# A change to a kernel

A Trainium2 kernel in Tile. Each change is traced through the code before it is run; then its result is given, and at the end why.

## The inputs

From the reference program:

~~~python
D_MODEL = 1024
BATCH = 1
SEQ = 256
DEPTH = 1
PLE_DIM = 256
EPS = 1e-6
SSD_HEADS = 16
SSD_HEAD_DIM = 64
SSD_INNER = SSD_HEADS * SSD_HEAD_DIM
SSD_GROUPS = 2
SSD_STATE = 64
SSD_CONV = 4
SSD_CHUNK = 128
SSD_CONV_CH = SSD_INNER + 2 * SSD_GROUPS * SSD_STATE
ATT_HEADS = 16
ATT_HEAD_DIM = 64
ATT_INNER = ATT_HEADS * ATT_HEAD_DIM
MOBA_BLOCK = 256
MOBA_TOPK = 3
MOBA_QCHUNK = 16
ROPE_THETA = 10000.0
IN_SPLITS = (SSD_INNER, SSD_CONV_CH, SSD_HEADS, ATT_INNER, ATT_INNER, ATT_INNER, D_MODEL, D_MODEL)
IN_WIDTH = 7440
N_GROUPS = 4
EXPERTS_PER_GROUP = 8
TOPK_IN_GROUP = 2
D_EXPERT = 256
kernel_name = "hybrid_ssd_moba_hiermoe_block"
~~~

The reference program's inputs, by name, type and shape:

~~~text
x: float32 [1, 256, 1024]
p: float32 [1, 1, 256, 256]
positions: int32 [1, 256]
attn_norm_w: float32 [1, 1024]
w_in: float32 [1, 1024, 7440]
conv_w: float32 [1, 4, 1280]
conv_b: float32 [1, 1280]
dt_bias: float32 [1, 16]
a_log: float32 [1, 16]
d_skip: float32 [1, 16]
ssd_norm_w: float32 [1, 1024]
w_ssd_out: float32 [1, 1024, 1024]
w_attn_out: float32 [1, 1024, 1024]
w_out: float32 [1, 1024, 1024]
moe_norm_w: float32 [1, 1024]
w_router_group: float32 [1, 1024, 4]
b_router_group: float32 [1, 4]
w_router_expert: float32 [1, 1024, 32]
b_router_expert: float32 [1, 32]
w_exp_gate: float32 [1, 4, 8, 1024, 256]
w_exp_up: float32 [1, 4, 8, 1024, 256]
w_exp_down: float32 [1, 4, 8, 256, 1024]
ple_norm_w: float32 [1, 1024]
w_ple: float32 [1, 256, 1024]
w_ple_gate: float32 [1, 1024, 1024]
final_norm_w: float32 [1024]
~~~

## The kernel

This version passes the check below. Parts that the changes do not touch are left out, as marked.

~~~python
from collections import deque
import numpy as np
import concourse.bass as bass
import concourse.tile as tile
from concourse import mybir
from concourse.bass import ds
F32 = mybir.dt.float32
F32R = mybir.dt.float32r
BF16 = mybir.dt.bfloat16
I32 = mybir.dt.int32
U32 = mybir.dt.uint32
AF = mybir.ActivationFunctionType
OP = mybir.AluOpType
AX = mybir.AxisListType
ET = mybir.EngineType
PSUM = bass.MemoryType.PSUM
DRAM = bass.MemoryType.DRAM
P = 128
D = 1024
S = 256
NT = S // P
NK = D // P
NE = 32
CAP = 32
PREFETCH = {171: 5, 100: 2, 170: 1, 130: 3, 108: 1, 155: 5}
SPLIT_AHEAD = 2
# ... lines 27 to 37 stand in the diff
MAXOV = 16
EPS = 1e-6
NPAGE = 24
NQUART = 4
BIG = -1.0e30
MAGIC = 12582912.0
IN_CHUNKS = (
# ... lines 45 to 47 left out
    + [("z0", 0, 512), ("z1", 512, 512)]
    + [("gs0", 5392, 512), ("gs1", 5904, 512), ("ga0", 6416, 512), ("ga1", 6928, 512)]
)
def columns(widths):
    at, o = {}, 0
    for n, w in widths:
        at[n] = (o, w)
# ... lines 55 to 61 stand in the diff
def two_over_pi_parts():
    from fractions import Fraction
    two_pi = Fraction("6.28318530717958647692528676655900576839433879875021164194988918461563281257241799725606965")
    r = 1 / two_pi
    parts = []
    e = -2
    for _ in range(6):
        q = Fraction(2) ** (e - 11)
        n = r // q
        parts.append(float(n * q))
        r -= n * q
        e -= 11
    return parts
def split_row_blocks(w, cols):
    out = []
    for c0, cw in cols:
# ... lines 78 to 83 stand in the diff
    half = [(0, 512), (512, 512)]
    c = np.zeros((P, CSTW), np.float32)
    ca = np.zeros((P, CSAW), np.float32)
    i = np.arange(P)
    def put(n, v):
        m, d = (CST, c) if n in CST else (EARLY, ca)
        d[:, m[n][0]:m[n][0] + m[n][1]] = v
    put("triu", i[:, None] <= i[None, :])
    put("ones", 1.0)
    put("cmask", np.where(i[None, :] <= i[:, None], 0.0, BIG))
    put("invf", 10000.0 ** (-np.arange(32) / 32))
    put("slot1", np.arange(1, 33))
    put("io32", np.arange(32))
    put("gid", np.arange(32) // 8)
    put("io16", np.arange(16))
    put("eid", i[:, None])
    put("r32", CAP * np.arange(1, 9))
# ... lines 101 to 107 stand in the diff
    ], axis=1)
    par1 = np.concatenate([
        np.concatenate([feature_cols(f("conv_w")[t]) for t in range(4)], axis=1),
        feature_cols(f("conv_b")),
        feature_cols(f("ssd_norm_w")),
        feature_cols(np.repeat(f("d_skip"), 64)),
        every(f("a_log")),
        every(f("dt_bias")),
    ], axis=1)
    wr = np.concatenate([f("w_router_group"), f("w_router_expert")], axis=1)
    return {
        "ident": np.eye(P, dtype=np.float32),
        "cst": c,
        "rank_c": np.concatenate([i[:, None] < i[None, :], np.ones((P, P))], axis=1).astype(mybir.dt.np(BF16)),
        "csa": ca,
        "par": np.ascontiguousarray(par),
        "par1": np.ascontiguousarray(par1),
        "x": np.asarray(a["x"])[0],
        "p": np.asarray(a["p"])[0, 0],
        "pos": np.ascontiguousarray(np.asarray(a["positions"])[0].reshape(NT, P).T),
        "anw": f("attn_norm_w")[None],
        "fnw": np.asarray(a["final_norm_w"])[None],
        "wr": np.ascontiguousarray(wr.reshape(NK, P, 36).transpose(1, 0, 2)),
        "w_in": split_row_blocks(f("w_in"), [(c0, cw) for _, c0, cw in IN_CHUNKS]),
        "w_so": split_row_blocks(f("w_ssd_out"), half),
        "w_ao": split_row_blocks(f("w_attn_out"), half),
# ... lines 134 to 142 stand in the diff
    with ExitStack() as ctx:
        ctx.enter_context(tc.manual_schedule(engines={ET.SP}))
        emit(ctx, tc, nc, A, out)
def emit(ctx, tc, nc, A, out):
    V, SC, PE, G, SP = nc.vector, nc.scalar, nc.tensor, nc.gpsimd, nc.sync
    kp = ctx.enter_context(tc.tile_pool(name="keep", bufs=1))
    sm = ctx.enter_context(tc.tile_pool(name="small", bufs=2))
    pgp = ctx.enter_context(tc.tile_pool(name="pages", bufs=NPAGE))
    qp = ctx.enter_context(tc.tile_pool(name="quarter", bufs=NQUART))
    psp = ctx.enter_context(tc.tile_pool(name="psum", bufs=1, space=PSUM))
    drp = ctx.enter_context(tc.tile_pool(name="dram", bufs=1, space=DRAM))
    def pg(shape, name, dt=F32):
        return pgp.tile([P] + shape, dt, tag="pg", name=name)
    def qt(shape, name, dt=F32):
        return qp.tile([P] + shape, dt, tag="qt", name=name)
    def acc(name, n=2):
        return [psp.tile([P, 512], F32, tag="acc", name=f"{name}_{i}", bufs=4) for i in range(n)]
    def ps1(shape, name, parts=P, dt=F32):
        return psp.tile([parts] + shape, dt, tag="s", name=name, bufs=2)
    def ps2(shape, name, parts=P, dt=F32):
        return psp.tile([parts] + shape, dt, tag="pt", name=name, bufs=1)
    def ps3(shape, name, parts=P):
        return psp.tile([parts] + shape, F32, tag="o", name=name, bufs=1)
    mm = lambda o, l, r, start, stop: PE.matmul(o, l, r, start=start, stop=stop, skip_group_check=True)
    def mmh(o, l, r, start, stop):
        with tc.high_priority(offset=FIRST):
            mm(o, l, r, start, stop)
# ... lines 170 to 172 left out
    par = kp.tile([P, PARW], F32, name="par")
    C = lambda n: cst[:, CST[n][0]:CST[n][0] + CST[n][1]]
    R = lambda n: par[:, PAR[n][0]:PAR[n][0] + PAR[n][1]]
    x_sb = pg([NT, D], "x_sb")
# ... lines 177 to 179 left out
    def et(shape, parts=P):
        n = int(np.prod(shape))
# ... lines 182 to 184 left out
        if len(shape) == 1:
            return a
        names = "abcd"[:len(shape)]
        return a.rearrange(f"p ({' '.join(names)}) -> p {' '.join(names)}", **dict(zip(names, shape)))
    xn = pg([NT, D], "xn")
    spread = lambda n: bass.AP(tensor=A[n].tensor, offset=A[n].offset, ap=[[0, P], [1, D]])
    ident = kp.tile([P, P], F32, name="ident")
    anb = pg([D], "anb")
    for c in range(2):
        SP.dma_start(x_sb[:, 0, 512 * c:512 * c + 512], A["x"][0:P, 512 * c:512 * c + 512])
    SP.dma_start(ident, A["ident"])
    SP.dma_start(anb, spread("anw"))
    blocks = []
    off = 0
    for n, c0, cw in IN_CHUNKS:
        for h in range(2):
            blocks.append((n, h, "w_in", off, cw))
            off += P * 4 * cw
    for src in ("w_so", "w_ao"):
        for c in range(2):
            for h in range(2):
                blocks.append((f"{src}{c}", h, src, (c * 2 + h) * P * 2048, 512))
    for h in range(2):
        for c in range(2):
            blocks.append((f"w_o{c}", h, "w_o", (c * 2 + h) * P * 2048, 512))
    raws, his, los = {}, {}, {}
    def w_load(b):
        n, h, src, off, cw = blocks[b]
# ... lines 213 to 215 left out
        for o, n in ((0, 2 * cw), (2 * cw, 2 * cw)) if b == 0 else ((0, 4 * cw),):
            SP.dma_start(tf[:, o:o + n], bass.AP(tensor=A[src].tensor, offset=A[src].offset + off + o,
                                                 ap=[[4 * cw, P], [1, n]]))
            if b == 0 and o == 0:
                SP.dma_start(x_sb[:, 1, :], A["x"][P:2 * P, :])
    def split(hi, lo, raw, pieces, scales=None):
        n = raw.shape[1]
        if scales is not None:
            for i in range(n):
                sc = scales[:, i:i + 1]
                SC.activation(hi[:, i], raw[:, i], AF.Copy, scale=sc)
                V.scalar_tensor_tensor(lo[:, i], raw[:, i], sc, hi[:, i].bitcast(F32), op0=OP.mult, op1=OP.subtract)
            return
        st = n // pieces
        for i in range(pieces):
            split_rows(hi, lo, raw, slice(i * st, (i + 1) * st))
    def split_rows(hi, lo, raw, s):
        SC.copy(hi[:, s], raw[:, s])
        V.tensor_tensor(lo[:, s], raw[:, s], hi[:, s].bitcast(F32), op=OP.subtract)
    def w_split(b):
        cw = blocks[b][4]
        his[b], los[b] = pg([4, cw], f"wh{b}", F32R), pg([4, cw], f"wl{b}", F32R)
        with tc.high_priority(offset=SPLIT_FIRST if b > 2 else 1):
            split(his[b], los[b], raws.pop(b), 2)
# ... lines 240 to 251 left out
    def rms_inv(ss, n, scale, eps, name, E=V):
        v = sm.tile([P, n], F32, name="v" + name, tag="rv")
        r = sm.tile([P, n], F32, name="r" + name, tag="rr")
        E.tensor_scalar(v, ss, scale, eps, op0=OP.mult, op1=OP.add)
# ... lines 256 to 281 left out
    def norm_transpose(t, j, between=lambda: None):
        ts_ = slice(t * P, (t + 1) * P)
        pt = ps1([4, P], f"hTp{t}{j}")
# ... lines 285 to 288 left out
        ks = slice(4 * j, 4 * j + 4)
# ... lines 290 to 293 left out
    def row_splits(b):
        his[b], los[b] = (pg([4, blocks[b][4]], f"w{i}{b}", F32R) for i in "hl")
        rows = iter(range(4))
# ... lines 297 to 303 left out
    rows = row_splits(0)
# ... lines 305 to 331 left out
        V.tensor_scalar(rd, pr, MAGIC, MAGIC, op0=OP.add, op1=OP.subtract)
        V.tensor_tensor(pr, pr, rd, op=OP.subtract)
# ... lines 334 to 336 left out
        V.tensor_scalar(r2, q, MAGIC, MAGIC, op0=OP.add, op1=OP.subtract)
        V.tensor_tensor(q, q, r2, op=OP.subtract)
# ... lines 339 to 341 left out
        for i, dst in enumerate((cs, sn)):
# ... lines 343 to 346 left out
    T = {}
# ... lines 348 to 364 left out
    def tm_chunk(b0, cw, name):
        ps = acc(name)
        order = [(h, t) for h in range(2) for t in range(NT)]
        for h, t in sorted(order, key=lambda a: a[1]) if b0 == 0 else order:
            ensure(b0 + h, 0 if b0 == 0 and t == 0 else None)
            hi, lo = his[b0 + h], los[b0 + h]
            for k4 in range(4):
# ... lines 372 to 379 left out
                if b0 == 0 and (k, t) == (3, 0):
                    rows = row_splits(1)
# ... lines 382 to 408 left out
        V.scalar_tensor_tensor(u, raw, 1.0, u, op0=OP.add, op1=OP.mult)
    def ev_bc():
        ssd_s = pg([4, 512], "ssd_s")
        T["ssd_s"] = ssd_s
        raw = ssd_s[:, 0].rearrange("p (f s) -> p f s", f=2)
# ... lines 414 to 461 left out
        SC.activation(u, ab, AF.Exp, scale=-1.0)
        V.tensor_scalar(d, u, 2.0, None, op0=OP.add)
        V.reciprocal(d, d)
        V.tensor_tensor(s, u, d, op=OP.mult)
        V.tensor_tensor(z, s, s, op=OP.mult)
# ... lines 467 to 469 left out
        V.scalar_tensor_tensor(q, q, 2.0, s, op0=OP.add, op1=OP.mult)
# ... lines 471 to 477 left out
    def ssd():
# ... lines 479 to 552 left out
        for _ in range(4):
            yield
        for i in range(0, NK, 2):
            py = ps1([2, NT, P], f"y{i}")
            for a in range(2):
                for c in range(NT):
                    for hh in range(2):
                        hd = 2 * (i + a) + hh
                        o = py[64 * hh:64 * hh + 64, a, c, :]
                        mm(o, Xdt[:, c, hd * 64:hd * 64 + 64], LT[c][:, hd, :], True, c == 0)
                    if c == 1:
                        for hh in range(2):
                            hd = 2 * (i + a) + hh
# ... lines 566 to 574 left out
    def ssd_norm():
        y, gz = T.pop("xs"), T.pop("gz")
        pss = ps2([2, NT, 64], "ssq")
        for g in range(2):
# ... lines 579 to 584 left out
            for t in range(NT):
                mm(pss[:, g, t, :], sr[:, t * P:(t + 1) * P], E_("ones")[:, 0:64], True, True)
        sc_ = sm.tile([P, 4], F32, name="ssqc", bufs=1)
        V.tensor_copy(sc_.rearrange("p (g t) -> p g t", g=2), pss[:, :, :, 0])
        inv = rms_inv(sc_, 4, 1.0 / 512, 4 * EPS, "ssd")
        for _ in range(3):
            yield
        pib = ps1([4, P], "invb")
        for j in range(4):
            PE.transpose(pib[:, j, :], inv[:, j:j + 1].to_broadcast([P, P]), ident)
        hi, lo = pg([NK, S], "yn_hi", F32R), pg([NK, S], "yn_lo", F32R)
        for f in range(NK):
# ... lines 597 to 599 left out
        for j in range(2):
            s = slice(4 * j, 4 * j + 4)
            SC.copy(hi[:, s], y[:, s])
            V.tensor_tensor(lo[:, s], y[:, s], hi[:, s].bitcast(F32), op=OP.subtract)
        T["yn_hi"], T["yn_lo"] = hi, lo
        yield
    def rope(w):
        src = T.pop(w)
        dst = pg([NK, S], f"rT{w}")
        for t in range(NT):
            xv = src[:, t, :].rearrange("p (h d) -> p h d", d=64)
            tt = pg([2, 16, 64], f"ro{w}{t}")
            t1, t2 = tt[:, 0], tt[:, 1]
            cs = trig["cs"][:, t, None, :].to_broadcast([P, 16, 64])
            V.tensor_tensor(t1, xv, cs, op=OP.mult)
            for a in range(2):
                sn = trig["sn"][:, t, None, 32 * a:32 * a + 32].to_broadcast([P, 16, 32])
# ... lines 617 to 620 left out
            for j in range(2):
                pt = ps2([4, P], f"rt{w}{t}{j}")
                for f in range(4):
                    PE.transpose(pt[:, f, :], t1f[:, (4 * j + f) * P:(4 * j + f + 1) * P], ident)
                SC.copy(dst[:, 4 * j:4 * j + 4, t * P:(t + 1) * P], pt)
                yield
        T[f"r{w}"] = dst
    cm0 = E_("cmask")
    cm1 = early[:, EARLY["zero"][0]:EARLY["zero"][0] + 256]
    def attention():
        qT, kT, v = T.pop("r0"), T.pop("r1"), T.pop(2)
        OT_hi, OT_lo = pg([NK, S], "OT_hi", F32R), pg([NK, S], "OT_lo", F32R)
        H = 16
        pexp, ptT, po = {}, {}, {}
        def scores(h):
            f, b = h // 2, slice(64 * (h % 2), 64 * (h % 2) + 64)
            s = ps1([3 * P], f"sc{h}")
            mm(s[:, 0:P], qT[b, f, 0:P], kT[b, f, 0:P], True, True)
            mm(s[:, P:3 * P], qT[b, f, P:S], kT[b, f, :], True, True)
            m = sm.tile([P, 2], F32, name=f"m{h}", tag="m", bufs=3)
            sm_ = qt([3 * P], f"sm{h}")
            V.tensor_tensor_reduce(out=sm_[:, 0:P], in0=s[:, 0:P], in1=cm0, scale=1.0, scalar=-3.0e38, op0=OP.add, op1=OP.max, accum_out=m[:, 0:1])
            V.tensor_tensor_reduce(out=sm_[:, P:], in0=s[:, P:], in1=cm1, scale=1.0, scalar=-3.0e38, op0=OP.add, op1=OP.max, accum_out=m[:, 1:2])
            nm = sm.tile([P, 2], F32, name=f"nm{h}", tag="nm", bufs=3)
            V.tensor_scalar(nm, m, -0.125, None, op0=OP.mult)
            e = qt([3 * P], f"e{h}")
            su = sm.tile([P, 2], F32, name=f"su{h}", tag="su", bufs=3)
            SC.activation(e[:, 0:P], sm_[:, 0:P], AF.Exp, scale=0.125, bias=nm[:, 0:1], accum_out=su[:, 0:1])
            SC.activation(e[:, P:], sm_[:, P:], AF.Exp, scale=0.125, bias=nm[:, 1:2], accum_out=su[:, 1:2])
# ... lines 650 to 653 left out
        def trans(h):
            e = pexp.pop(h)
            pt = ps2([3, P], f"eT{h}")
            for j in range(3):
                PE.transpose(pt[:, j, :], e[:, j * P:(j + 1) * P], ident)
            t = qt([3, P], f"eTs{h}")
            (SC.copy if h % 2 else V.tensor_copy)(t, pt)
            ptT[h] = t
        def pv(f):
            o = ps3([S], f"o{f}")
            for j in range(2):
                for hh in range(2):
# ... lines 666 to 668 left out
                    mm(o[64 * hh:64 * hh + 64, j * P:S], v[:, j, 64 * h:64 * h + 64], t[:, r[0]:r[1]], j == 0, j == 1)
            for hh in range(2):
                ptT.pop(2 * f + hh)
            SC.copy(OT_hi[:, f, :], o)
            V.tensor_tensor(OT_lo[:, f, :], o, OT_hi[:, f, :].bitcast(F32), op=OP.subtract)
        for h in range(H + 3):
            if h < H:
                scores(h)
                yield
            if 0 <= h - 1 < H:
                trans(h - 1)
                yield
            if h >= 3 and h % 2:
                pv((h - 3) // 2)
# ... lines 683 to 696 stand in the diff
        else:
# ... lines 698 to 727 stand in the diff
            while sides:
                try:
                    next(sides[0])
                    break
                except StopIteration:
                    sides.popleft()
    step_no = [0]
    PRE = PREFETCH
# ... lines 736 to 743 stand in the diff
    b = 0
    T["dtv"] = kp.tile([P, NT, 16], F32, name="dtv")
    for n, c0, cw in IN_CHUNKS:
        if n[0] == "t":
            run(tm_chunk(b, cw, "ps_" + n))
            if n == "t0":
                xn = anb = None
# ... lines 751 to 756 left out
        elif n[0] == "x":
            ev_x(int(n[1]))
            if n == "x1":
                sides.append(ssd())
        elif n[0] == "t":
# ... lines 762 to 767 left out
            if n == "t2":
                sides.append(rope(0))
            if n == "t4":
                sides.append(rope(1))
            if n == "t6":
                sides.append(attention())
# ... lines 774 to 780 left out
    for c in range(2):
        run(fm_chunk(b, 4, T["yn_hi"], T["yn_lo"], f"ps_so{c}"))
        b += 2
        for i, ps in enumerate(T.pop(f"ps_so{c}")):
            o = T["tgs"][:, 4 * c + 2 * i:4 * c + 2 * i + 2]
            V.scalar_tensor_tensor(o, o, 1.0, ps, op0=OP.add, op1=OP.mult)
    T.pop("yn_hi"), T.pop("yn_lo")
    while sides:
        step()
    mT = []
    for c in range(2):
        mT.append(pg([2, 4, S], f"mT{c}", F32R))
# ... lines 793 to 795 left out
        for i, ps in enumerate(T.pop(f"ps_ao{c}")):
            s = slice(4 * c + 2 * i, 4 * c + 2 * i + 2)
            V.scalar_tensor_tensor(ta[:, s], ta[:, s], 1.0, ps, op0=OP.add, op1=OP.mult)
            V.tensor_tensor(ta[:, s], ta[:, s], ts_[:, s], op=OP.add)
            d = mT[c][:, :, 2 * i:2 * i + 2]
            SC.copy(d[:, 0], ta[:, s])
            V.tensor_tensor(d[:, 1], ta[:, s], d[:, 0].bitcast(F32), op=OP.subtract)
    for n in ("tga", "tgs", "OT_hi", "OT_lo"):
        T.pop(n)
# ... lines 805 to 811 stand in the diff
        c = a // 512
        bb = b + 2 * h + c
        cols = slice(a - 512 * c, a - 512 * c + n)
        hi, lo = his[bb], los[bb]
        for k4 in k4s:
            k = 4 * h + k4
            o = psos[t, a][:, 0:n]
            ts_ = slice(t * P, (t + 1) * P)
            mm(o, mT[h][:, 0, k4, ts_], hi[:, k4, cols], k == 0, False)
            mm(o, mT[h][:, 0, k4, ts_], lo[:, k4, cols], False, False)
            mm(o, mT[h][:, 1, k4, ts_], hi[:, k4, cols], False, k == NK - 1)
            if k4 % 2:
                tick()
    for c in range(2):
# ... lines 826 to 829 left out
        his.pop(b + c), los.pop(b + c)
# ... lines 831 to 833 left out
    G.memset(lg[:, :, 4:8], BIG)
    mk = kp.tile([P, NT, NE], BF16, name="mk")
    comb = kp.tile([P, NT, NE], F32, name="comb")
    rk1 = kp.tile([P, NT, NE], F32, name="rk1")
    fac = kp.tile([P, NT, 2], F32, name="fac")
    nov_i = kp.tile([1, 1], I32, name="nov")
    def tn(shape, name, dt=F32, bufs=2):
        return sm.tile([P] + shape, dt, name=name, tag=name.rstrip("01"), bufs=bufs)
    half = lambda c: slice(512 * c, 512 * c + 512)
    ssm = [kp.tile([P, 2 + t], F32, name=f"ssm{t}") for t in range(NT)]
    xmT, plg, invm, top = {}, {}, {}, {}
    def x_mid(t, a, n):
        s = slice(a, a + n)
        V.scalar_tensor_tensor(x_sb[:, t, s], psos[t, a][:, 0:n], 0.5, x_sb[:, t, s],
# ... lines 848 to 858 stand in the diff
            PE.transpose(pt[:, i, :], x_sb[:, t, (k0 + i) * P:(k0 + i + 1) * P], ident)
        xT = qt([n, P], f"xmTs{t}{k0}")
        SC.copy(xT, pt)
        for i in range(n):
            xmT[t, k0 + i] = xT[:, i]
    def x_logits(t, ks):
        if ks[0] == 0:
            plg[t] = (ps2 if t else ps3)([64], f"plg{t}")
        for k in ks:
            mm(plg[t], xmT.pop((t, k)), wrw[:, k, :], k == 0, k == NK - 1)
    def x_inv(t):
        sst = tn([1], f"sst{t}")
        V.tensor_reduce(sst, ssm[t], axis=AX.X, op=OP.add)
        invm[t] = rms_inv(sst, 1, 1.0 / D, EPS, f"m{t}")
# ... lines 873 to 875 left out
    def choose(t):
        inv = invm[t]
        V.scalar_tensor_tensor(lg[:, t, 0:4], plg[t][:, 0:4], inv, R("br")[:, 0:4], op0=OP.mult, op1=OP.add)
        V.scalar_tensor_tensor(lg[:, t, 8:40], plg[t][:, 4:36], inv, R("br")[:, 4:36], op0=OP.mult, op1=OP.add)
        g8, gi = tn([8], f"g8{t}"), tn([8], f"gi{t}", U32)
        V.max(g8, lg[:, t, 0:8])
        yield
        V.max_index(gi, g8, lg[:, t, 0:8])
        yield
        el = tn([NE], f"el{t}")
        V.tensor_scalar(el, C("gid"), gi[:, 0:1], BIG, op0=OP.not_equal, op1=OP.mult)
        yield
        V.tensor_tensor(el, el, lg[:, t, 8:40], op=OP.add)
        yield
        e8, ei = tn([8], f"e8{t}"), tn([8], f"ei{t}", U32)
        V.max(e8, el)
        yield
        V.max_index(ei, e8, el)
        yield
        oh1 = tn([NE], f"oh1{t}")
        V.tensor_scalar(oh1, C("io32"), ei[:, 0:1], None, op0=OP.is_equal)
        yield
        V.scalar_tensor_tensor(mk[:, t, :], C("io32"), ei[:, 1:2], oh1, op0=OP.is_equal, op1=OP.add)
        top[t] = g8, e8, oh1, el
    def rank(t):
        prk = (ps2 if t else ps3)([NE], f"prk{t}")
        if t:
            mm(prk, onesb, mk[:, 0, :], True, False)
        mm(prk, trisb, mk[:, t, :], t == 0, True)
        V.scalar_tensor_tensor(rk1[:, t, :], prk, 1.0, mk[:, t, :], op0=OP.add, op1=OP.mult)
    def combine(t):
        g8, e8, oh1, oh2 = top[t]
        ng = tn([1], f"ng{t}")
        V.tensor_scalar(ng, g8[:, 0:1], -1.0, None, op0=OP.mult)
        d2 = tn([1], f"dd{t}")
        V.tensor_tensor(d2, e8[:, 1:2], e8[:, 0:1], op=OP.subtract)
        ge, gs = tn([4], f"ge{t}"), tn([1], f"gs{t}")
        SC.activation(ge, lg[:, t, 0:4], AF.Exp, bias=ng, accum_out=gs)
        SC.activation(d2, d2, AF.Exp)
        yield
        V.tensor_tensor(oh2, mk[:, t, :], oh1, op=OP.subtract)
        yield
        x_fac(t)
        yield
        V.scalar_tensor_tensor(gs, d2, 1.0, gs, op0=OP.add, op1=OP.mult)
        yield
        V.reciprocal(gs, gs)
        V.scalar_tensor_tensor(oh2, oh2, d2, oh1, op0=OP.mult, op1=OP.add)
        yield
        V.tensor_scalar(comb[:, t, :], oh2, gs, None, op0=OP.mult)
    def weave(*gens):
        gens = list(gens)
        while gens:
            for g in list(gens):
                try:
                    next(g)
                except StopIteration:
                    gens.remove(g)
    def count_rounds():
        pc = ps3([1], "ocount", parts=NE)
        for t in range(NT):
            mm(pc, mk[:, t, :], onesb[:, 0:1], t == 0, t == NT - 1)
        cnt, more, total = tn([1], "ocn0")[0:NE], tn([8], "omore", BF16, 1)[0:NE], tn([1], "ototal", F32, 1)[0:1]
        V.tensor_copy(cnt, pc)
        yield
        V.tensor_scalar(more, C("r32")[0:NE], cnt, None, op0=OP.is_lt)
        yield
        pm = ps3([8], "omorep", parts=1)
        mm(pm, onesb[0:NE, 0:1], more, True, True)
        for _ in range(4):
            yield
        V.tensor_reduce(total, pm, axis=AX.X, op=OP.add)
        yield
# ... lines 949 to 972 stand in the diff
    ensure(b + 2), ensure(b + 3)
    out_proj(1, 0, 0, 512, range(4))
    x_mid(0, 0, 512)
    x_square(0, 0, 512, 0)
    out_proj(1, 0, 512, 512, (0, 1))
    x_trans(0, 0, 4)
    out_proj(1, 0, 512, 512, (2, 3))
    x_mid(0, 512, 512)
    x_square(0, 512, 512, 1)
    out_proj(1, 1, 0, 512, (0, 1))
    x_trans(0, 4, 4)
# ... lines 984 to 997 stand in the diff
    out_proj(1, 1, 512, 256, range(4))
    x_mid(1, 512, 256)
    x_trans(1, 0, 4)
    x_square(1, 512, 256, 1)
    weave(first)
    out_proj(1, 1, 768, 256, (0, 1))
    x_trans(1, 4, 2)
    out_proj(1, 1, 768, 256, (2, 3))
    his.pop(b + 3), los.pop(b + 3)
    mT = None
    x_mid(1, 768, 256)
    x_square(1, 768, 256, 2)
    x_logits(1, range(3))
    x_trans(1, 6, 2)
# ... lines 1012 to 1051 stand in the diff
            mm(pf, sel(t), fac[:, t, :], t == 0, t == NT - 1)
        f = sm.tile([P, 2], F32, name="f" + name, tag="f", bufs=2)
        V.tensor_copy(f[0:n], pf)
        return f
    def hidden(pgu, f, n, name, filler=lambda: None):
        hq = qt([512], "hq" + name)
        hd = hq[:, 0:256]
        SC.activation(hd[0:n], pgu[:, 0:256], AF.Tanh, scale=f[0:n, 0:1])
        V.scalar_tensor_tensor(hd[0:n], hd[0:n], 1.0, pgu[:, 0:256], op0=OP.add, op1=OP.mult)
        V.scalar_tensor_tensor(hd[0:n], hd[0:n], f[0:n, 1:2], pgu[:, 256:512], op0=OP.mult, op1=OP.mult)
# ... lines 1062 to 1068 stand in the diff
    def weights_T(sq, sw, n, name):
        pw = ps2([NT, P], "swT" + name, parts=n)
        for t in range(NT):
            PE.transpose(pw[:, t, :], sq[:, t * n:(t + 1) * n], ident)
# ... lines 1073 to 1097 stand in the diff
                for j in js:
                    mm(py[n][32 * j:32 * j + 32, :], hT[:, c, 32 * j:32 * j + 32],
                       EW["d", 4 * q + j][:, c, 512 * n:512 * n + 512], c == 0, c == 1)
# ... lines 1101 to 1111 stand in the diff
            if (q, i) == (7, 1):
                sw, f = combine_weights(q, sel)
# ... lines 1114 to 1124 stand in the diff
        if q == 7:
            return sw, hT
        py = acc(f"py{q}")
        down(q, range(4), py, hT)
        prefetch(4)
        y = [qt([512], f"ye{q}{c}") for c in range(2)]
        for c in range(2):
            (V.tensor_copy if c else SC.copy)(y[c], py[c])
        scatter(sw, y, P, str(q))
    def overflow_rounds():
        nov = nc.values_load(nov_i, min_val=0, max_val=MAXOV - 1,
                             skip_runtime_bounds_check_because="512 choices fill at most 15 rounds beyond the first")
        with tc.For_i(0, nov, 1) as it:
            work = qt([512], "owork")
            pc = ps2([1], "ocnt", parts=NE)
            for t in range(NT):
                mm(pc, mk[:, t, :], onesb[:, 0:1], t == 0, t == NT - 1)
            ind = work[0:NE, 0:8]
            cnt = tn([1], "ocn1")[0:NE]
            V.tensor_copy(cnt, pc)
            V.tensor_scalar(ind, C("r32")[0:NE], cnt, None, op0=OP.is_lt)
            ext, extb = tn([1], "oext")[0:NE], tn([1], "oexb", BF16)[0:NE]
            V.tensor_reduce(ext, ind, axis=AX.X, op=OP.add)
            V.tensor_copy(extb, ext)
            pb = ps2([1], "obase", parts=NE)
            mm(pb, trisb[0:NE, 0:NE], extb, True, True)
            base = tn([1], "obs")[0:NE]
            V.tensor_copy(base, pb)
            posr = work[0:NE, 8:16]
            V.tensor_scalar(posr, C("io16")[0:NE, 0:8], base, None, op0=OP.add)
            oh = work[0:NE, 128:128 + 8 * MAXOV].rearrange("p (r i) -> p r i", r=8)
            V.tensor_tensor(oh, C("io16")[0:NE, None, :].to_broadcast([NE, 8, MAXOV]),
                            posr[:, :, None].to_broadcast([NE, 8, MAXOV]), op=OP.is_equal)
            V.tensor_tensor(oh, oh, ind[:, :, None].to_broadcast([NE, 8, MAXOV]), op=OP.mult)
            rhs, rhsb = work[0:NE, 16:16 + 2 * MAXOV], work[0:NE, 48:48 + MAXOV].bitcast(BF16)
            V.tensor_reduce(rhs[:, 0:MAXOV], oh.rearrange("p r i -> p i r"), axis=AX.X, op=OP.add)
            V.tensor_scalar(rhs[:, 0:MAXOV], rhs[:, 0:MAXOV], C("eid")[0:NE], None, op0=OP.mult)
            V.tensor_tensor(oh, oh, C("r32")[0:NE, :, None].to_broadcast([NE, 8, MAXOV]), op=OP.mult)
# ... lines 1163 to 1165 left out
            mm(pl, onesb[0:NE, :], rhsb, True, True)
# ... lines 1167 to 1170 left out
            e = nc.values_load(lsi[0:1, ds(it, 1)], engines=[ET.SP, ET.DVE], min_val=0, max_val=NE - 1,
                               skip_runtime_bounds_check_because="an index of an expert")
            cur = sm.tile([P, NT, 2], F32, name="ocur", bufs=1)
            off = sm.tile([P, 1], F32, name="ooff", bufs=1)
            V.tensor_copy(off, lst[:, ds(it + MAXOV, 1)])
            V.tensor_copy(cur[:, :, 0:1], rk1[:, :, ds(e, 1)])
            V.tensor_copy(cur[:, :, 1:2], comb[:, :, ds(e, 1)])
            so = work[:, 128:128 + NT * CAP].rearrange("p (t c) -> p t c", t=NT)
            slots = work[:, 96:96 + CAP]
            V.tensor_scalar(slots, C("slot1"), off, None, op0=OP.add)
            for t in range(NT):
# ... lines 1182 to 1188 stand in the diff
                    ow = qt([2, 256], f"o{w}{k2}")
                    SP.dma_start(ow, A[w][ds(e, 1)].rearrange("a (p k) f -> p (a k) f", k=NK)[:, k2:k2 + 2, :])
                    for k in range(2):
                        mm(pgu[:, 256 * i:256 * i + 256], g[:, k2 + k, :], ow[:, k, :], k2 + k == 0, k2 + k == NK - 1)
            g = ow = None
            sw = weights_T(work[:, 192:192 + NT * CAP], work[:, 256:512], CAP, "o")
            f = factors(lambda t: so[:, t], CAP, "o")
            hT = hidden(pgu, f, CAP, "o")
            for n in range(2):
                s = slice(512 * n, 512 * n + 512)
                py = ps1([512], f"pyo{n}", parts=CAP)
                for c in range(2):
                    ow = qt([512], f"owd{n}{c}")
                    SP.dma_start(ow, A["w_d"][ds(e, 1)].rearrange("a (p c) d -> p (a c) d", c=2)[:, c, s])
                    mm(py, hT[:, c, 0:CAP], ow, c == 0, c == 1)
                ow = None
                y = qt([512], f"yo{n}")
                SC.copy(y[0:CAP], py)
# ... lines 1207 to 1216 stand in the diff
        for t in range(NT):
            PE.transpose(ppt[:, k, t * P:(t + 1) * P], pin[:, t, k * P:(k + 1) * P], ident)
    pT = qt([2, S], "pT")
    SC.copy(pT, ppt)
    pe_ = pg([NT, D], "pemb")
    end = tc.manual_schedule(engines={ET.PE, ET.Activation, ET.DVE, ET.Pool})
    end.__enter__()
    half = lambda c: slice(512 * c, 512 * c + 512)
    def embed(pieces):
        for t, c in pieces:
            pp = acc(f"pp{t}{c}", 1)[0]
            for k in range(2):
                mm(pp, pT[:, k, t * P:(t + 1) * P], wple[:, k, half(c)], k == 0, k == 1)
            SC.activation(pe_[:, t, half(c)], pp, AF.Copy, scale=0.5)
    sw, hT = quad(7, lambda: embed(((0, 0), (0, 1), (1, 0))))
    embed(((1, 1),))
    wple = pT = None
    py = acc("py7")
# ... lines 1235 to 1237 left out
    y = [qt([512], f"ye7{c}") for c in range(2)]
    SC.copy(y[0], py[0])
    V.tensor_copy(y[1], py[1])
    po = {}
    def scatter7(t, c):
        po[t, c] = acc(f"sca7{t}{c}", 1)[0]
        mm(po[t, c], sw[:, t, :], y[c], True, True)
    def add7(t, c):
        V.tensor_tensor(y_sb[:, t, half(c)], y_sb[:, t, half(c)], po.pop((t, c)), op=OP.add)
    x3_hi, x3_lo = pg([NK, S], "x3_hi", F32R), pg([NK, S], "x3_lo", F32R)
    def x3_T(t, j):
        pt = ps1([4, P], f"x3T{t}{j}")
        for k4 in range(4):
            k = 4 * j + k4
            PE.transpose(pt[:, k4, :], y_sb[:, t, k * P:(k + 1) * P], ident)
        d = (slice(None), slice(4 * j, 4 * j + 4), slice(t * P, (t + 1) * P))
        return d, pt
    def x3_out(d, pt):
        SC.copy(x3_hi[d], pt)
        V.tensor_tensor(x3_lo[d], pt, x3_hi[d].bitcast(F32), op=OP.subtract)
    gw = {}
    def gate_hi(kh, c, rows):
        if (kh, c) not in gw:
            gw[kh, c] = [pg([4, 512], f"pg{i}{kh}{c}", F32R) for i in "hl"]
        raw = pgraw[PG_ORDER.index((kh, c))]
        for i in rows:
            SC.activation(gw[kh, c][0][:, i], raw[:, i], AF.Copy, scale=R("pnw")[:, 4 * kh + i:4 * kh + i + 1])
    def gate_lo(kh, c, rows):
        hi, lo = gw[kh, c]
        raw = pgraw[PG_ORDER.index((kh, c))]
        for i in rows:
            sc = R("pnw")[:, 4 * kh + i:4 * kh + i + 1]
            V.scalar_tensor_tensor(lo[:, i], raw[:, i], sc, hi[:, i].bitcast(F32), op0=OP.mult, op1=OP.subtract)
    def gate_rows(kh, c, rows):
        gate_hi(kh, c, rows)
        gate_lo(kh, c, rows)
    pgate = {}
    def ple_gate(t, a, n, kh, passes=((0, 1, 2),)):
        if (t, a) not in pgate:
            pgate[t, a] = acc(f"pgate{t}{a}", 1)[0] if a < 768 else ps3([512], "pgateq")
        o = pgate[t, a][:, 0:n]
        ts_, s = slice(t * P, (t + 1) * P), slice(a % 512, a % 512 + n)
        hi, lo = gw[kh, a // 512]
        for ps in passes:
            for k4 in range(4):
                k = 4 * kh + k4
                for p in ps:
                    mm(o, (x3_lo if p == 1 else x3_hi)[:, k, ts_], (lo if p == 2 else hi)[:, k4, s],
                       k == p == 0, k == NK - 1 and p == 2)
    inv3 = {}
    def inverse3(t):
        ss = tn([1], f"ss3{t}")
        SC.activation(junk[:, t], y_sb[:, t, :], AF.Square, accum_out=ss)
        inv = rms_inv(ss, 1, 1.0 / D, EPS, f"p{t}")
        inv3[t] = tn([1], f"hinv{t}")
        V.tensor_scalar(inv3[t], inv, 0.5, None, op0=OP.mult)
    fnw = tail["fnw"]
    fin, ssf, fac3 = {}, {}, {}
    def gated(t, a, n):
        if t not in fin:
            fin[t], ssf[t] = pg([2, D], f"fin{t}"), []
        SC.activation(fin[t][:, 0, a:a + n], pgate[t, a][:, 0:n], AF.Tanh, scale=inv3[t])
    def add_gated(t, a, n, between=lambda: None):
# ... lines 1301 to 1304 left out
        V.tensor_tensor(y_sb[:, t, s], y_sb[:, t, s], th, op=OP.add)
    def squares(t, a, n):
        s = slice(a, a + n)
        ssf[t].append(tn([1], f"ssf{t}{a}", F32, 1))
        SC.activation(fin[t][:, 0, s], y_sb[:, t, s], AF.Square, accum_out=ssf[t][-1])
    def mean_square(t, i):
        u = tn([1], f"vf{t}{i}")
        V.tensor_scalar(u, ssf[t][i], 1.0 / D, fac3[t] if i else EPS, op0=OP.mult, op1=OP.add)
# ... lines 1313 to 1397 left out
~~~

## The check

Each version is built for the chip and then run in the instruction-level simulator with its race detector on. The run must end, and the outputs must be finite and agree with the reference within bounds. A version can fail by a data race, a semaphore race, a deadlock, NaN or inf, wrong values, a read of memory that it has not written, or a refusal by the build. The simulator fills memory that was never written with NaN and refuses most reads of bytes that still belong to an earlier tile. Tile gives a tile its slot at its first write; tiles of one tag take their slots in the order in which the code first writes them, while other ready work may be reordered; a deadlock over slots is found when the kernel is built. The race detector takes semaphore waits and drains, with what follows from them, as order. Queue order serves between TensorE's matmuls and transposes, except in the row-tile case below; on another engine it does not order a compute instruction's write after an earlier compute instruction's read, whatever the distance. It also counts as data races, when nothing orders them, two engines on one PSUM bank and 32-partition quadrant, reads included; two matmuls from different row tiles of one tiling mode into one bank and quadrant; and two Pool instructions in which different Q7 cores both read or both write the same 16 partitions, the cores being counted from each operand's start partition. A wait on an engine's compute instruction covers its earlier compute instructions. Most reads of SBUF or PSUM bytes last written under another tensor's name are refused, padding included.

## Change 1, to the kernel above

~~~diff
--- before.py
+++ after.py
@@ -27,11 +27,11 @@
 SPLIT_UNTIL = 56
 LOAD_AHEAD = 4
 LOAD_UNTIL = 26
-NPRE = 20
+NPRE = 22
 FIRST = 1
 NT1 = ((6, 0), (7, 0))
 OUT_ACT = 384
-GU_ORDER = {(0, 0): ((0, 1), (2, 3)), (7, 1): ((0, 1, 2), (3,))}
+GU_ORDER = {(7, 1): ((0, 1, 2), (3,))}
 EARLY_SPLITS = 5
 SPLIT_FIRST = 260
 PLE_AT = 80
@@ -55,7 +55,7 @@
         o += w
     return at, o
 CST, CSTW = columns((("slot1", 32), ("io32", 32), ("gid", 32), ("io16", 16), ("eid", 1), ("r32", 8)))
-PAR, PARW = columns((("mnw", 8), ("rnw", 8), ("pnw", 8), ("br", 36)))
+PAR, PARW = columns((("mnw", 8), ("pnw", 8), ("br", 36)))
 EARLY, EARLYW = columns((("triu", 128), ("zero", 128), ("cmask", 128), ("ones", 128), ("invf", 32),
                          ("cw", 40), ("cb", 10), ("snw", 8), ("dskip", 8), ("alog", 16), ("dtb", 16)))
 CSAW = EARLY["cw"][0]
@@ -78,6 +78,9 @@
         for h in range(2):
             out.append(w[h * 512:(h + 1) * 512, c0:c0 + cw].reshape(4, P, cw).transpose(1, 0, 2).reshape(-1))
     return np.concatenate(out)
+def rows_apart(w):
+    e, r, c = w.shape
+    return np.ascontiguousarray(w.reshape(e, r // P, P, c).transpose(0, 2, 1, 3)).reshape(e, r, c)
 def feature_cols(v):
     return v.reshape(-1, P).T
 def lay_out(a):
@@ -101,7 +104,6 @@
     f = lambda n: np.asarray(a[n])[0]
     every = lambda v: np.broadcast_to(v, (P, len(v)))
     par = np.concatenate([
-        f("moe_norm_w").reshape(P, NK),
         feature_cols(f("moe_norm_w")),
         feature_cols(f("ple_norm_w")),
         every(np.concatenate([f("b_router_group"), f("b_router_expert")])),
@@ -134,9 +136,9 @@
         "w_o": split_row_blocks(f("w_out"), half),
         "w_pg": split_row_blocks(f("w_ple_gate"), half),
         "w_ple": f("w_ple"),
-        "w_g": f("w_exp_gate").reshape(NE, D, 256),
-        "w_u": f("w_exp_up").reshape(NE, D, 256),
-        "w_d": f("w_exp_down").reshape(NE, 256, D),
+        "w_g": rows_apart(f("w_exp_gate").reshape(NE, D, 256)),
+        "w_u": rows_apart(f("w_exp_up").reshape(NE, D, 256)),
+        "w_d": rows_apart(f("w_exp_down").reshape(NE, 256, D)),
     }
 def build(tc, nc, A, out):
     from contextlib import ExitStack
@@ -683,14 +685,10 @@
                 yield
         T["OT_hi"], T["OT_lo"] = OT_hi, OT_lo
     EW = {}
+    PG_ORDER = [(0, 0), (0, 1), (1, 0), (1, 1)]
+    pgraw, tail = [], {}
     nload = [0]
-    def expert_load():
-        i = nload[0]
-        if i >= 3 * NE:
-            return
-        nload[0] += 1
-        q, r = divmod(i, 12)
-        e, w = 4 * q + r % 4, "gud"[r // 4]
+    def expert_load(e, w):
         if w == "d":
             t = pg([2, D], f"wd{e}")
             SP.dma_start(t, A["w_d"][e].rearrange("(p c) d -> p c d", c=2))
@@ -698,30 +696,29 @@
             t = pg([NK, 256], f"w{w}{e}")
             SP.dma_start(t, A["w_" + w][e].rearrange("(p k) f -> p k f", k=NK))
         EW[w, e] = t
-    PG_ORDER = [(0, 0), (0, 1), (1, 0), (1, 1)]
-    pgraw, tail = [], {}
     def ple_load():
         tail["pin"] = qt([NT, 256], "pin")
         SP.dma_start(tail["pin"], A["p"].rearrange("(t p) f -> p t f", p=P))
         tail["wple"] = pg([2, D], "wple")
         SP.dma_start(tail["wple"], A["w_ple"].rearrange("(k p) d -> p k d", p=P))
-    def ple_gate_load():
-        for kh, c in PG_ORDER:
-            raw = pg([4, 512], f"pgr{kh}{c}")
-            SP.dma_start(raw.rearrange("p k c -> p (k c)"),
-                         bass.AP(tensor=A["w_pg"].tensor, offset=A["w_pg"].offset + (2 * c + kh) * P * 2048,
-                                 ap=[[2048, P], [1, 2048]]))
-            pgraw.append(raw)
+    def ple_gate_load(kh, c):
+        raw = pg([4, 512], f"pgr{kh}{c}")
+        SP.dma_start(raw.rearrange("p k c -> p (k c)"),
+                     bass.AP(tensor=A["w_pg"].tensor, offset=A["w_pg"].offset + (2 * c + kh) * P * 2048,
+                             ap=[[2048, P], [1, 2048]]))
+        pgraw.append(raw)
+    def fnw_load():
         tail["fnw"] = pg([D], "fnwb")
         SP.dma_start(tail["fnw"], spread("fnw"))
+    queue = deque((expert_load, 4 * q + j, w) for q in range(NE // 4) for w in "gud" for j in range(4))
+    queue.insert(PLE_AT, (ple_load,))
+    queue.extend((ple_gate_load, kh, c) for kh, c in PG_ORDER)
+    queue.append((fnw_load,))
     def prefetch(n):
-        for _ in range(n):
-            if nload[0] < 3 * NE:
-                expert_load()
-                if nload[0] == PLE_AT:
-                    ple_load()
-                if nload[0] == 3 * NE:
-                    ple_gate_load()
+        for _ in range(min(n, len(queue))):
+            f, *a = queue.popleft()
+            f(*a)
+            nload[0] += 1
     sides = deque()
     def step(n=1):
         for _ in range(n):
@@ -736,8 +733,7 @@
     def tick():
         step()
         step_no[0] += 1
-        for _ in range(PRE.get(step_no[0], 0)):
-            expert_load()
+        prefetch(PRE.get(step_no[0], 0))
     def run(gen):
         for _ in gen:
             tick()
@@ -805,7 +801,7 @@
     wrw = qt([NK, 64], "wrw")
     G.memset(wrw, 0.0)
     SP.dma_start(wrw[:, :, 0:36], A["wr"])
-    V.tensor_tensor(wrw[:, :, 0:36], wrw[:, :, 0:36], R("rnw")[:, :, None].to_broadcast([P, NK, 36]), op=OP.mult)
+    V.tensor_tensor(wrw[:, :, 0:36], wrw[:, :, 0:36], R("mnw")[:, :, None].to_broadcast([P, NK, 36]), op=OP.mult)
     psos = {(t, 512 * c): a for t in range(NT) for c, a in enumerate(acc(f"pso{t}"))}
     psos[1, 768] = ps1([256], "pso1q")
     def out_proj(h, t, a, n, k4s):
@@ -848,11 +844,6 @@
                                op0=OP.mult, op1=OP.add)
     def x_square(t, a, n, i):
         SC.activation(qt([n], f"sqm{t}{i}"), x_sb[:, t, a:a + n], AF.Square, accum_out=ssm[t][:, i:i + 1])
-    def x_hi(t, c):
-        SC.copy(xm_hi[:, t, half(c)], x_sb[:, t, half(c)])
-    def x_lo(t, c, E=V):
-        s = half(c)
-        E.tensor_tensor(xm_lo[:, t, s], x_sb[:, t, s], xm_hi[:, t, s].bitcast(F32), op=OP.subtract)
     def x_trans(t, k0, n):
         pt = ps1([n, P], f"xmT{t}{k0}")
         for i in range(n):
@@ -949,24 +940,25 @@
         V.tensor_copy(nov_i, total)
         yield
     def select(sel, q, t):
-        V.tensor_tensor(sel[:, t], rk1[:, t, 4 * q:4 * q + 8, None].to_broadcast([P, 8, CAP]),
-                        C("slot1")[:, None, :].to_broadcast([P, 8, CAP]), op=OP.is_equal)
+        V.tensor_tensor(sel[:, t], rk1[:, t, 4 * q:4 * q + 4, None].to_broadcast([P, 4, CAP]),
+                        C("slot1")[:, None, :].to_broadcast([P, 4, CAP]), op=OP.is_equal)
     def new_sel(q):
-        return sm.tile([P, NT, 8, CAP], F32R, name=f"sel{q}", tag="sel", bufs=1)
-    def gather_mm(pgt, j, t, sel, srcs):
-        for k2 in range(2):
-            for i, src in enumerate(srcs):
-                mm(pgt[:, k2, :], src[:, t, 2 * j + k2::NK], sel, t + k2 + i == 0,
-                   t == NT - 1 and i == len(srcs) - 1)
-    def gather_out(dst, pgt, j, split=(2, 0, 2, 0)):
-        for k2 in range(2):
-            k = 2 * j + k2
-            if split[j] > k2:
-                SC.activation(dst[:, k, :], pgt[:, k2, :], AF.Copy, scale=R("mnw")[:, k:k + 1])
-            else:
-                V.tensor_scalar(dst[:, k, :], pgt[:, k2, :], R("mnw")[:, k:k + 1], None, op0=OP.mult)
-    def gather_tile(n, name):
-        return acc("gat" + name, 1)[0][:, 0:2 * n].rearrange("p (k n) -> p k n", k=2)
+        return sm.tile([P, NT, 4, CAP], F32, name=f"sel{q}", tag="sel", bufs=2)
+    def flat(sel, t):
+        return sel[:, t].rearrange("p e c -> p (e c)")
+    def gather_tiles(n, name):
+        return [a[:, 0:4 * n].rearrange("p (k n) -> p k n", k=4) for a in acc("gat" + name)]
+    def gather_mm(pgts, t, rhs):
+        for k in range(NK):
+            mm(pgts[k // 4][:, k % 4, :], x_sb[:, t, k * P:(k + 1) * P], rhs, t + k % 4 == 0, t == NT - 1)
+    def gather_out(dst, pgts, ks, E):
+        k, n = ks[0], len(ks)
+        o = pgts[k // 4][:, k % 4:k % 4 + n]
+        if E is V:
+            V.tensor_tensor(dst[:, k:k + n, :], o, R("mnw")[:, k:k + n, None].to_broadcast(list(o.shape)), op=OP.mult)
+        else:
+            for i in range(n):
+                SC.activation(dst[:, k + i, :], o[:, i], AF.Copy, scale=R("mnw")[:, k + i:k + i + 1])
     hTg = {}
     middle = tc.manual_schedule(engines={ET.PE, ET.Activation, ET.DVE, ET.Pool})
     middle.__enter__()
@@ -984,14 +976,9 @@
     x_inv(0)
     out_proj(1, 1, 0, 512, (2, 3))
     his.pop(b + 2), los.pop(b + 2)
-    xm_hi = pg([NT, D], "xm_hi", F32R)
-    prefetch(1)
     x_logits(0, range(8))
     x_mid(1, 0, 512)
     x_square(1, 0, 512, 0)
-    xm_lo = pg([NT, D], "xm_lo", F32R)
-    x_hi(0, 0), x_hi(0, 1), x_hi(1, 0)
-    x_lo(0, 0, G), x_lo(0, 1, G)
     first = choose(0)
     for _ in range(5):
         next(first)
@@ -1012,40 +999,40 @@
     x_inv(1)
     rank(0)
     x_logits(1, range(3, 8))
-    x_lo(1, 0, G), x_hi(1, 1), x_lo(1, 1, G)
     sel = new_sel(0)
     select(sel, 0, 0)
-    flat = lambda t: sel[:, t].rearrange("p e c -> p (e c)")
-    weave(choose(1), combine(0))
-    pgts = [gather_tile(256, f"0{j}") for j in range(4)]
-    for j in range(4):
-        gather_mm(pgts[j], j, 0, flat(0), (xm_hi, xm_lo))
+    weave(choose(1))
+    pgts = gather_tiles(P, "0")
+    gather_mm(pgts, 0, flat(sel, 0))
     rank(1)
     select(sel, 0, 1)
     hT0 = pg([NK, 256], "hTg0")
-    rounds = count_rounds()
-    next(rounds)
-    for j in range(2):
-        gather_mm(pgts[j], j, 1, flat(1), (xm_hi, xm_lo))
-    weave(combine(1), rounds)
-    for j in range(2, 4):
-        gather_mm(pgts[j], j, 1, flat(1), (xm_hi, xm_lo))
-    for j in range(4):
-        gather_out(hT0, pgts[j], j, (2, 2, 0, 2))
-    hTg[0], hTg[1] = (hT0, sel), (hT0, sel)
+    gather_mm(pgts, 1, flat(sel, 1))
+    weave(combine(0))
+    for k in (0, 4):
+        gather_out(hT0[:, :, 0:P], pgts, (k, k + 1), V)
+        gather_out(hT0[:, :, 0:P], pgts, (k + 2, k + 3), SC)
+    hTg[0], hTg["page"] = (hT0[:, :, 0:P], sel), hT0
+    weave(combine(1))
     prefetch(NPRE - nload[0])
-    xm_hi = xm_lo = None
-    y_sb = pg([NT, D], "y_sb")
-    V.tensor_copy(y_sb[:, 0], x_sb[:, 0])
-    V.tensor_copy(y_sb[:, 1, 384:D], x_sb[:, 1, 384:D]), SC.copy(y_sb[:, 1, 0:384], x_sb[:, 1, 0:384])
     middle.__exit__(None, None, None)
+    for _ in count_rounds():
+        pass
     pgts = psos = wrw = None
-    def gather(dst, rhs_of, n, name, srcs):
-        for j in range(4):
-            pgt = gather_tile(n, f"{name}{j}")
-            for t in range(NT):
-                gather_mm(pgt, j, t, rhs_of(t), srcs)
-            gather_out(dst, pgt, j)
+    def gather(dst, rhs_of, n, name, E=V):
+        pgts = gather_tiles(n, name)
+        for t in range(NT):
+            gather_mm(pgts, t, rhs_of(t))
+        gather_out(dst, pgts, range(4), V)
+        gather_out(dst, pgts, range(4, 8), E)
+    def gather_quad(q):
+        if q % 2 == 0:
+            hTg["page"] = pg([NK, 256], f"hTg{q}")
+        g, sel = hTg["page"][:, :, P * (q % 2):P * (q % 2) + P], new_sel(q)
+        for t in range(NT):
+            select(sel, q, t)
+        gather(g, lambda t: flat(sel, t), P, str(q), SC)
+        hTg[q] = g, sel
     def factors(sel, n, name):
         pf = ps3([2], "pf" + name, parts=n)
         for t in range(NT):
@@ -1062,7 +1049,7 @@
         filler()
         pt = ps2([2, n], "hdT" + name)
         for c in range(2):
-            PE.transpose(pt[:, c, :], hd[0:n, c::2], ident[0:n, 0:n])
+            PE.transpose(pt[:, c, :], hd[0:n, c * P:(c + 1) * P], ident[0:n, 0:n])
         hT = hq[:, 256:512].rearrange("p (c n) -> p c n", c=2)
         SC.copy(hT[:, :, 0:n], pt)
         return hT
@@ -1073,25 +1060,23 @@
         sw = sw.rearrange("p (t n) -> p t n", t=NT)
         SC.copy(sw[0:n], pw)
         return sw
+    ys = []
     def scatter(sw, y, n, name):
+        before = ys[0] if ys else x_sb
+        if not ys:
+            ys.append(pg([NT, D], "y_sb"))
         for t in range(NT):
             for c, po in enumerate(acc(f"sca{name}{t}")):
                 s = slice(512 * c, 512 * c + 512)
                 mm(po, sw[0:n, t, :], y[c][0:n], True, True)
-                V.tensor_tensor(y_sb[:, t, s], y_sb[:, t, s], po, op=OP.add)
-    def gather_pair(q):
-        g, sel = pg([NK, 256], f"hTg{q}"), new_sel(q)
-        for t in range(NT):
-            select(sel, q, t)
-        gather(g, lambda t: sel[:, t].rearrange("p e c -> p (e c)").bitcast(F32), 256, str(q), (x_sb,))
-        hTg[q], hTg[q + 1] = (g, sel), (g, sel)
+                V.tensor_tensor(ys[0][:, t, s], before[:, t, s], po, op=OP.add)
     def combine_weights(q, sel):
         sq = qt([512], f"selw{q}")
         for t in range(NT):
-            V.tensor_tensor(sq[:, t * P:(t + 1) * P].rearrange("p (e c) -> p e c", e=4), sel[:, t].bitcast(F32),
+            V.tensor_tensor(sq[:, t * P:(t + 1) * P].rearrange("p (e c) -> p e c", e=4), sel[:, t],
                             comb[:, t, 4 * q:4 * q + 4, None].to_broadcast([P, 4, CAP]), op=OP.mult)
         sw = weights_T(sq, sq[:, 256:512], P, str(q))
-        return sw, factors(lambda t: sel[:, t].rearrange("p e c -> p (e c)").bitcast(F32), P, str(q))
+        return sw, factors(lambda t: flat(sel, t), P, str(q))
     def down(q, js, py, hT):
         for c in range(2):
             for n in range(2):
@@ -1101,11 +1086,11 @@
         for j in js:
             EW.pop(("d", 4 * q + j))
     def quad(q, filler=lambda: None):
-        if q in (2, 4, 6):
-            gather_pair(q)
+        if q:
+            gather_quad(q)
         g, sel = hTg.pop(q)
-        sel = sel[:, :, 4 * (q % 2):4 * (q % 2) + 4, :]
-        o0 = P * (q % 2)
+        if q % 2:
+            hTg.pop("page")
         es = range(4 * q, 4 * q + 4)
         pgu = ps1([512], f"gu{q}")
         for i, w in enumerate("gu"):
@@ -1114,11 +1099,11 @@
             for js in GU_ORDER.get((q, i), ((0, 1, 2, 3),)):
                 for k in range(NK):
                     for j in js:
-                        mm(pgu[32 * j:32 * j + 32, 256 * i:256 * i + 256], g[:, k, o0 + 32 * j:o0 + 32 * j + 32],
+                        mm(pgu[32 * j:32 * j + 32, 256 * i:256 * i + 256], g[:, k, 32 * j:32 * j + 32],
                            EW[w, 4 * q + j][:, k, :], k == 0, k == NK - 1)
                 for j in js:
                     EW.pop((w, 4 * q + j))
-                prefetch(len(js))
+                prefetch(len(js) - (q == 0 and i == 1))
         if q < 7:
             sw, f = combine_weights(q, sel)
         hT = hidden(pgu, f, P, str(q), filler)
@@ -1182,7 +1167,7 @@
                 V.tensor_scalar(so[:, t], slots, cur[:, t, 0:1], None, op0=OP.is_equal)
                 V.tensor_scalar(work[:, 192 + t * CAP:192 + (t + 1) * CAP], so[:, t], cur[:, t, 1:2], None, op0=OP.mult)
             g = qt([NK, CAP], "ohTg")
-            gather(g, lambda t: so[:, t], CAP, "o", (x_sb,))
+            gather(g, lambda t: so[:, t], CAP, "o")
             pgu = ps1([512], "guo", parts=CAP)
             for i, w in enumerate(("w_g", "w_u")):
                 for k2 in range(0, NK, 2):
@@ -1207,10 +1192,13 @@
                 for t in range(NT):
                     po = acc(f"scao{n}{t}", 1)[0]
                     mm(po, sw[0:CAP, t, :], y[0:CAP], True, True)
-                    V.tensor_tensor(y_sb[:, t, s], y_sb[:, t, s], po, op=OP.add)
-    overflow_rounds()
+                    V.tensor_tensor(ys[0][:, t, s], ys[0][:, t, s], po, op=OP.add)
     for q in range(7):
         quad(q)
+    while queue:
+        prefetch(1)
+    overflow_rounds()
+    y_sb = ys[0]
     pin, wple = tail["pin"], tail.pop("wple")
     ppt = ps2([2, S], "ppT")
     for k in range(2):
~~~

### Trace

1. Hunks in order.
- NPRE 20→22; GU_ORDER loses (0, 0).
- PAR loses "rnw"; lay_out drops the first mnw block; rows_apart is applied to w_g, w_u, w_d.
- Loads move into one `queue`; `prefetch` pops it; `tick` calls `prefetch`. Tag pg, but `pin` tag qt; SP queue.
- wrw is scaled by "mnw".
- x_hi, x_lo, xm_hi, xm_lo and one `prefetch(1)` go.
- sel becomes [P, NT, 4, 32] F32, bufs=2. Gathers use two acc tiles, each [4, n], with x_sb as lhsT.
- Middle block is reordered; count_rounds leaves the manual block; the y_sb copy goes.
- hidden transposes contiguous halves; y_sb is first written in scatter.
- quad gathers per quad; quad 0 prefetches one fewer.
- overflow_rounds moves after quad 6 and after the queue drain.

2. Layout. rows_apart gives new row p·8+k = old row k·128+p. The load "(p k) f -> p k f" then puts old row k·128+p at [p, k]. gather_mm's lhsT `x_sb[:, t, k * P:(k + 1) * P]` puts feature k·128+p on output partition p, and feature_cols gives mnw[p, k] = v[k·128+p]. For w_d, [p, c] holds old row c·128+p, matching `hd[0:n, c * P:(c + 1) * P]`. The overflow loads use the same rearranges, and `[:, c, s]` agrees. All indices match.

3. Router scale. `wr.reshape(NK, P, 36).transpose(1, 0, 2)` gives wr[p, k] = row k·128+p, and x_trans transposes contiguous blocks. In the old par the second block, "rnw", was feature_cols; the new "mnw" is that same block. par width is 8+8+36 = 52 = PARW. Values are unchanged.

4. PSUM start flags. `start = t + k % 4 == 0`: true at t=0 for k=0 and k=4, the first matmul into each of the two acc banks. The Trainium skill, "PSUM — Partial Sum Buffer", states that such a matmul clears the written-bits over the whole bank on the quadrants written, so later groups on disjoint columns overwrite. M=128 covers four quadrants. t=0: k=1..3 overwrite columns 128..511; t=1: all add. For n=32 the columns are 0..127, same logic. Sums are right. In the middle block, rank(1) and choose use tags pt and o, other banks, so no start lands between t=0 and t=1.

5. acc slots (bufs=4). psos holds four; the last reader is x_mid(1, 512, 256), as (1, 768) sits in ps1. Both gather tiles are written after x_mid(1, 768, 256), so slots are free in PE order. The old code needed four here, the new two. In later quads: gather 2, py 2, scatter 2+2; py is copied to y before scatter needs slots three and four of its run. No cycle arises.

6. Bank sharing. In the middle block, gather_out reads pgts[0] with V (k 0,1) and SC (k 2,3): two engines on one bank. Tile serializes same-bank pairs of two engines within one tensor, and both views come from one acc tile. The removed `gather_out` with split (2, 2, 0, 2) kept each tile on one engine, so this access is new; the serialization adds waits that follow program order: V(0,1), SC(2,3), V(4,5), SC(6,7). These run forward only. In `gather` as `gather_quad` calls it, V takes pgts[0] and SC pgts[1], separate banks. V's tensor_tensor has one PSUM input and one SBUF broadcast, fp32 out, which is legal.

7. Moved reads. combine(0) now follows gather_mm; it reads top[0] tiles (tn, bufs=2, tags shared by t=0 and 1), two live, within two slots. comb and fac are first read in quad 0's combine_weights, after both combines. count_rounds reads mk, both t written, and uses ps3 after prk0 and plg0 have been read; nov_i is written before overflow_rounds.

8. y_sb. Quad 0's scatter writes ys[0][:, t, s] for t=0,1 and c=0,1 from x_sb + po, all 2×1024 columns. Later readers follow. The overflow loop now comes after seven scatters and adds into ys[0]; addition order only changes rounding. x_sb stays unmodified for all gathers, including quad 7's, since no scatter writes it.

9. hTg page. Quad 0 uses columns 0:128 of hT0, quad 1 writes 128:256 through hTg["page"], then pops it. q=2,4,6 make new pages; q=7 uses hTg6's upper half, so that page stays live across the For_i loop. Reads `g[:, k, 32j:32j+32]` lie within written halves. sel with two slots: sel q is last read in quad q's combine_weights, before sel q+2 is written.

10. Queue count. Items: 96 + 1 + 4 + 1 = 102. Before quad 0, nload = 22: quad 0's twelve and quad 1's g, u, d4, d5. Quad 0 pops 4 + 3 + 4 = 11 → 33. Quads 1..6 pop 12 each → 105 > 102, so the queue empties in quad 6. Quad q needs items up to 12q+11 (+1 past index 80) by `down`; quad 1 starts at 33 ≥ 24, quad 6 starts at 93 ≥ 85. Every EW entry exists when used; `tail` and pgraw are filled before line "pin, wple".

11. Page pressure, NPAGE=24. At `prefetch(NPRE - nload[0])`: x_sb, hT0, 22 weights = 24, provided no other page is live; mT, his and los were dropped. The old count was x_sb, hT0, y_sb and 20 loads = 23. Quad 0: g frees 4, loads 4 → 24; u frees 4, loads 3 → 23; down frees 4, loads 4 → 23; y_sb → 24. In flight: 21 weights. Quad 1: x_sb, y_sb, hT0, 21 = 24. After quad 1's u matmuls hT0 is freed, while four loads fill four freed slots → 23. Quad 2's hTg2 → 24. This repeats for even quads; ple_load takes one page (wple) plus a qt. Each new write waits only on matmuls earlier in program order.

12. Early prefetch. PRE sums to 17; the removed `prefetch(1)` lowers early demand, as do xm_hi and xm_lo. The last five loads wait for his/los pages freed in the middle block; SP has no later load these matmuls need, wrw's DMA being earlier.

13. Overflow loop, live tiles. Pages: x_sb, y_sb, hTg6, quad 7's 12, wple, 4 pgraw, fnw = 21, and the loop takes none. Tag qt (NQUART=4): pin was loaded at item 80, in quad 4 (33+36 = 69 at its start, 81 at its end), and is read only after the loop. Inside the loop: work lives to the last scatter (sw = work[:, 256:512]). During gate/up: work, g, ow = 3, plus pin = 4; ow tiles go one at a time. factors reads so in work. hidden: hq takes g's slot once the gu matmuls end. Down: pin, work, hq, owd00 → 4; owd01 follows after mm c=0. `y = qt("yo0")` needs owd01's slot, free after mm c=1. n=1: owd10 waits on yo0's release, after its two scatter matmuls, which precede in order. yo1 likewise. The peak is exactly 4, and each wait is on earlier work.

14. Quads with pin live: sq (holding sw), hq, y0, y1 plus pin = 5? hq is last read by `down`, before y is written, so y1 takes its slot: pin, sq, y0, y1 = 4. It fits. pin's own write needs a slot at quad 4's last prefetch: sq, then hq freed by down, pin, y0, y1 in order.

15. Weighing. No step reaches a fault. The tightest places are the page count at exactly 24, the qt count at 4 with pin held across the loop, and lines 1101–1124. The riskiest new access is the V and SC read of one gather bank in step 6, ordered because both views belong to one acc tile from `gather_tiles`. A slot deadlock at build is the residual risk. The forecast is a pass.

Verdict before the run: it passes the check (chance of passing: 66 in 100).

### Result

The version deadlocked.

~~~text
DeadlockException: Deadlock detected!
Tile owork_4477 (needed by I-4465, BassTileLoopBlock from kernel.py::1122) is waiting for a slot of tag 'qt' of pool 'quarter' (bufs=4); only 1 of that tag's slots is held (by pin_4105), but this control-flow block can't start until as many are free as its body uses.
If the tiles on a line above must be live at the same time, raise bufs= for their tag or give some of them another tag.
  line 1382, in kernel: with tile.TileContext(nc, schedule_with_timeline_sim=True) as tc:
~~~

## Trying a fix

The message names tag 'qt' of pool 'quarter', bufs=4: the loop block's `owork` cannot get its slots because `pin` holds one, and the block starts only when as many slots are free as its body uses. Step 13 counted pin plus three inside the loop and took four for enough, but tried no count at the block's entry. The change moved `overflow_rounds()` behind the quads and the queue drain. `ple_load` stands at place 80, so `tail["pin"]` is filled in quad 4, while its only printed readers, the transposes into `ppt`, follow the loop. The slot can never come free before it. A repair can keep every qt tile from living across the loop. Loading `pin` after the loop does so; a page for it would press on the full 24. `wple` uses tag pg, of which the body takes none.

~~~diff
--- before.py
+++ after.py
@@ -698,6 +698,4 @@
         EW[w, e] = t
     def ple_load():
-        tail["pin"] = qt([NT, 256], "pin")
-        SP.dma_start(tail["pin"], A["p"].rearrange("(t p) f -> p t f", p=P))
         tail["wple"] = pg([2, D], "wple")
         SP.dma_start(tail["wple"], A["w_ple"].rearrange("(k p) d -> p k d", p=P))
@@ -1200,5 +1198,6 @@
     overflow_rounds()
     y_sb = ys[0]
-    pin, wple = tail["pin"], tail.pop("wple")
+    pin, wple = qt([NT, 256], "pin"), tail.pop("wple")
+    SP.dma_start(pin, A["p"].rearrange("(t p) f -> p t f", p=P))
     ppt = ps2([2, S], "ppT")
     for k in range(2):
~~~

With `pin` first written after `overflow_rounds()`, quad 6's qt tiles have their last uses before the loop, so all four slots can be free at its entry. The DMA then takes one free slot before `pT`, and the tail has the same tiles as before the change. The queue keeps its 102 items and `wple` its page. The risk left is a fault hidden behind this one: the page count at 24 after the loop, or a race in the regrouped gathers. Chance of passing: 77 in 100.

The patched version passed the check.

The two runs together show that `pin` may not hold a qt slot across the loop; the hand-over of gathers and pages after it passed too, though not on a chip. The patch cures the fault for the check. It gives up loading `pin` during quad 4, ahead of the loop. The "full 24" pages concern the quads: at the loop step 13 counts 21, so a page for `pin` loaded at the queue's end is another place to mend, which no run tried.

## Why change 1 failed

The rule comes from the message: a control-flow block can start only when as many slots of a tag are free as its body uses. The printed body makes 17 qt tiles (owork, ohTg, eight `ow`, hq, four owd, two yo), and three free slots were refused; how the builder counts is not printed. Before the change `pin` held no slot at the loop's entry because `overflow_rounds()` ran before quad 0, ahead of `PLE_AT`.

On a chip. The build stops while the instructions are being ordered, so no program exists and nothing reaches a chip.

The trace in hindsight. Step 13 found the place, with pin "read only after the loop", and closed it with "The peak is exactly 4, and each wait is on earlier work." It assumed that a `For_i` body takes and frees slots as unrolled code does, which no printed line supports.

A qt tile that newly spans a dynamic loop using the same tag should have stayed an open deadlock risk. Step 15 named a slot deadlock as the residual risk, yet called the gather bank of step 6 the riskiest new access and forecast a pass. The patched version keeps that access and passed. The counts in steps 10 and 13 (102 items, 21 pages) recount correctly for the failing version.

To carry over. When a change moves a `tc.For_i` block, or moves a load across one, list every tile written before the loop and used again after it, but not in it, whose tag the body also uses, and compare the slots left free with those that the body uses. A tile-by-tile peak count does not clear it, because, where the body itself makes its tiles of that tag, the block needs as many slots of it free at entry as its body uses.
